# A change to a kernel

A Trainium2 kernel in Tile for eight cores. Each change is traced through the code before it is run; then its result is given, and at the end why.

## The inputs

From the reference program:

~~~python
D_MODEL = 1024
BATCH = 1
SEQ = 1024
DEPTH = 2
GRID_W = 64
CTX_LEN = 256
EPS = 1e-6
F_GROUPS = 4
F_GROUP_DIM = D_MODEL // 16
F_WIDTH = F_GROUPS * F_GROUP_DIM
M_HEADS = 4
M_HEAD_DIM = 3 * D_MODEL // 32
M_WIDTH = M_HEADS * M_HEAD_DIM
M_CHUNK = 64
K_CONV = 5
A_HEADS = 4
A_NOPE = 64
A_ROPE = 32
A_V = 3 * D_MODEL // 32
A_WIDTH = A_HEADS * A_V
Q_LORA = D_MODEL // 4
KV_LORA = D_MODEL // 8
Q_BLOCK = 128
ROPE_THETA = 10000.0
MLP_HIDDEN = 4 * D_MODEL
IN_WIDTHS = (F_WIDTH, M_WIDTH, M_WIDTH, M_WIDTH, M_WIDTH, 4 * M_HEADS, Q_LORA, KV_LORA, A_ROPE)
IN_WIDTH = F_WIDTH + 4 * M_WIDTH + 4 * M_HEADS + Q_LORA + KV_LORA + A_ROPE
MIX_WIDTH = F_WIDTH + M_WIDTH + A_WIDTH
kernel_name = "hybrid_fourier_mlstm_mla_dit_block"
_drawn_inputs = setup_float32
def setup_float32(seed: int = 0) -> dict:
    key = jax.random.key(0)
    ks = jax.random.split(key, 24)
    nrm = lambda k, shape, s: jax.random.normal(k, shape, jnp.float32) * s
    gain = lambda k, shape: 1.0 + 0.02 * jax.random.normal(k, shape, jnp.float32)
    f_bias = jnp.linspace(3.0, 6.0, M_HEADS, dtype=jnp.float32)
    z = jnp.zeros((M_HEADS,), jnp.float32)
    gate_base = jnp.concatenate([z, f_bias, z, f_bias])
    return {
        "x": nrm(ks[0], (BATCH, SEQ, D_MODEL), 1.0),
        "c": nrm(ks[1], (BATCH, D_MODEL), 1.0),
        "ctx": nrm(ks[2], (BATCH, CTX_LEN, D_MODEL), 1.0),
        "c_ctx": nrm(ks[3], (D_MODEL,), 1.0),
        "w_mod": nrm(ks[4], (DEPTH, D_MODEL, 6 * D_MODEL), 0.5 * D_MODEL ** -0.5),
        "b_mod": nrm(ks[5], (DEPTH, 6 * D_MODEL), 0.01),
        "g_norm1": gain(ks[6], (DEPTH, D_MODEL)),
        "g_norm2": gain(ks[7], (DEPTH, D_MODEL)),
        "w_in": nrm(ks[8], (DEPTH, D_MODEL, IN_WIDTH), D_MODEL ** -0.5),
        "b_gates": gate_base[None, :] + nrm(ks[9], (DEPTH, 4 * M_HEADS), 0.1),
        "conv_qk": nrm(ks[10], (DEPTH, K_CONV, 2 * M_WIDTH), K_CONV ** -0.5),
        "g_mlstm": gain(ks[11], (DEPTH, M_WIDTH)),
        "g_q_norm": gain(ks[12], (DEPTH, Q_LORA)),
        "g_kv_norm": gain(ks[13], (DEPTH, KV_LORA)),
        "w_uq": nrm(ks[14], (DEPTH, Q_LORA, A_HEADS * (A_NOPE + A_ROPE)), Q_LORA ** -0.5),
        "w_ukv": nrm(ks[15], (DEPTH, KV_LORA, A_HEADS * (A_NOPE + A_V)), KV_LORA ** -0.5),
        "w_out": nrm(ks[16], (DEPTH, MIX_WIDTH, D_MODEL), MIX_WIDTH ** -0.5),
        "w_up": nrm(ks[17], (DEPTH, D_MODEL, MLP_HIDDEN), D_MODEL ** -0.5),
        "w_down": nrm(ks[18], (DEPTH, MLP_HIDDEN, D_MODEL), MLP_HIDDEN ** -0.5),
        "g_final": gain(ks[19], (D_MODEL,)),
    }
def setup_float32(seed=0):
    import zlib
    import numpy as np
    out = dict(_drawn_inputs(seed))
    spreads = {}
    factors = {'ctx': 3.681,
     'g_norm1': 8.0,
     'g_norm2': 4.488,
     'g_mlstm': 8.0,
     'g_q_norm': 8.0,
     'g_kv_norm': 8.0,
     'g_final': 2.858}
    for name, (base, spread) in spreads.items():
        noise = np.random.default_rng([zlib.crc32(name.encode()), seed]).standard_normal(out[name].shape)
        drawn = base * np.exp(spread * noise) if base else spread * noise
        out[name] = __import__('jax').numpy.asarray(drawn.astype(out[name].dtype))
    for name, factor in factors.items():
        out[name] = (out[name] * factor).astype(out[name].dtype)
    return out
def setup_inputs():
    return {k: jnp.asarray(v).astype(jnp.bfloat16) for k, v in setup_float32(0).items()}
~~~

## The kernel

This version passes the check below. Parts that the changes do not touch are left out, as marked.

~~~python
import ml_dtypes
import numpy as np
import concourse.bass as bass
from concourse import mybir
BF = mybir.dt.bfloat16
F32 = mybir.dt.float32
F16 = mybir.dt.float16
ACT = mybir.ActivationFunctionType
ALU = mybir.AluOpType
AX = mybir.AxisListType
GROUPS = [list(range(8))]
NPBF = ml_dtypes.bfloat16
# ... lines 13 to 16 left out
RING = 10
# ... lines 18 to 28 left out
def _tables():
# ... lines 30 to 69 left out
    inc = np.zeros((8, 2, 8, 16), np.float32)
# ... lines 71 to 88 left out
def kernel(tc, ins, outs):
# ... lines 90 to 93 left out
    with tc.sbuf_pool(name="const", bufs=1) as cp, tc.sbuf_pool(name="wts", bufs=1) as wp, \
# ... lines 95 to 99 left out
        def gather(pairs, pattern_sizes, ns):
            with tc.collective(replica_groups=GROUPS, shared_outs=[d for d, _, _, _ in pairs], sems=1) as cc:
                (recv,) = cc.sems
                for dst, src, kind, pat in pairs:
                    cc.remote_dma_broadcast_einops(dst, src, remote_sem=recv, sizes=pattern_sizes, **{kind: pat})
                cc.wait_inc(recv, 16 * len(pairs), acquire=[d for d, _, _, _ in pairs], expected_ns=ns)
        stage = cp.tile([128, 128], BF, name="stage")
        xcin = kp.tile([128, 2, 1024], BF, name="xcin", tag="pfa")
# ... lines 108 to 113 left out
        gmb = cp.tile([128, 2, 384], BF, name="gmb")
# ... lines 115 to 129 left out
        def chunk(src, lo, hi):
            t_ = wp.tile([128, 8, 512], BF, name="wch", tag="wch", bufs=RING)
# ... lines 132 to 156 left out
        def w_load(l):
            a_ = wp.tile([128, 2, 384], BF, name="w_uq%d" % l, tag="w_uq")
            gated(nc.sync.dma_start(out=a_[:], in_=ins["w_uq"][l].rearrange("(k p) n -> p k n", p=128)))
            w_uq.append(a_)
            a_ = wp.tile([128, 640], BF, name="w_ukv%d" % l, tag="w_ukv")
            gated(nc.sync.dma_start(out=a_[:], in_=ins["w_ukv"][l]))
            w_ukv.append(a_)
        def late_loads2(i_):
            gate_on[0] = i_
            win[0] += [chunk(ins["w_in"][0], lo, hi) for lo, hi in WIN[5:]]
            gated(nc.sync.dma_start(out=gmb[:], in_=ins["g_mlstm"][:, :].partition_broadcast(128)))
# ... lines 168 to 174 left out
        rope, inc, hsel = pc32[:, 0:32], pc32[:, 32:288], pc32[:, 288:292]
# ... lines 176 to 200 left out
        FS = cp.tile([128, 8, 17], F32, name="FS")
        nc.vector.memset(FS[:, :, 0:1], 0.0)
# ... lines 203 to 215 left out
        nc.scalar.activation(th[:], vec[:, 0:16], ACT.Tanh, scale=0.5)
        nc.scalar.preload_act_table_set("natural_log_exp_and_others")
        sc_ = cp.tile([128, 16], F32, name="sc_")
        nc.vector.scalar_tensor_tensor(out=sc_[:], in0=th[:], scalar=1.0, in1=vec[:, 0:16], op0=ALU.add, op1=ALU.mult)
# ... lines 220 to 226 left out
        nc.gpsimd.tensor_tensor(out=diagw[0][:], in0=ident[0:96, None, 0:96].to_broadcast([96, 40, 96]),
                                in1=cw[:, 0:40, None].to_broadcast([96, 40, 96]), op=ALU.mult)
# ... lines 229 to 237 left out
        def modulation(l):
# ... lines 239 to 243 left out
            modi[0] = nc.vector.tensor_tensor(out=mine[:], in0=pm[:, 0:12].rearrange("p (i w) -> p i w", w=2),
                                    in1=vec[:, 56 + l * 6:62 + l * 6, None].to_broadcast([128, 6, 2]), op=ALU.add)
            every = cp.tile([128, 8, 6, 2], F32, name="modall%d" % l)
            gather([(every[:], mine[:], "repeat", "R p i w -> S p R i w")], None, 2500)
# ... lines 248 to 253 left out
        def rsqrt(dst, src, shape):
            n_, f_ = shape
            nc.scalar.activation(dst, src, ACT.Ln, bias=eps_t[0:n_])
            nc.scalar.activation(dst, dst, ACT.Exp, scale=-0.5)
        def norm_stats(TT):
            sq = kp.tile([128, 8, T], BF, name="sq", tag="snd")
            pm = ps()
            for k0, k1 in ((0, 3), (3, 6), (6, 8)):
                nc.scalar.activation(sq[:, k0:k1, 0:TT], xT[:, k0:k1, 0:TT], ACT.Square)
# ... lines 263 to 271 left out
        def norm_mod(l, gcol, shp, scp, TT, warm):
# ... lines 273 to 277 left out
            nc.vector.tensor_scalar(out=A[:], in0=modc[l][:, :, scp * 8:scp * 8 + 8], scalar1=1.0, scalar2=None, op0=ALU.add)
            nc.vector.tensor_tensor(out=A[:], in0=A[:], in1=vec[:, None, gcol:gcol + 8].to_broadcast([128, 2, 8]), op=ALU.mult)
            xn = kp.tile([128, 8, T], F16, name="xn", tag="pfa")
            h = kp.tile([128, 8, T], F16, name="hT", tag="hT")
            for g in range(4):
                nc.vector.tensor_tensor(out=xn[:, g * 2:g * 2 + 2, 0:TT], in0=xT[:, g * 2:g * 2 + 2, 0:TT], in1=rstd[:, None, 0:TT].to_broadcast([128, 2, TT]), op=ALU.mult)
                for k in range(g * 2, g * 2 + 2):
                    segs = [(0, 0, 128)] + ([(1, 128, 160)] if TT > 128 else [])
                    for w, a, b in segs:
                        sh = modc[l][:, w, shp * 8 + k:shp * 8 + k + 1]
                        if w == 0 and k not in (0, 3, 6):
                            nc.scalar.activation(h[:, k, a:b], xn[:, k, a:b], ACT.Identity, scale=A[:, w, k:k + 1], bias=sh)
                        else:
                            (nc.gpsimd if w else nc.vector).tensor_scalar(out=h[:, k, a:b], in0=xn[:, k, a:b], scalar1=A[:, w, k:k + 1], scalar2=sh, op0=ALU.mult, op1=ALU.add)
            return h
        def resid(l, gap, m, src, lat_only):
            segs = [(0, 0, 128)] + ([] if lat_only else [(1, 128, 160)])
            for w, a, b in segs:
                nc.vector.scalar_tensor_tensor(out=xT[:, m, a:b], in0=src[:, a:b], scalar=modc[l][:, w, gap * 8 + m:gap * 8 + m + 1],
                                               in1=xT[:, m, a:b], op0=ALU.mult, op1=ALU.add)
# ... lines 298 to 311 left out
        def prep_keys(l):
            wukT[l] = kp.tile([64, 4, 128], F16, name="wukT", tag="wukT")
            pt = ps(F16)
            for hd in range(4):
                nc.tensor.transpose(pt[0:64, hd * 128:(hd + 1) * 128], wkv_s[l][:, hd * 160:hd * 160 + 64], identh[:])
            nc.scalar.copy(out=wukT[l][:], in_=pt[0:64, 0:512].rearrange("p (h c) -> p h c", h=4))
        ropes = cp.tile([128, 32], F32, name="ropes")
        negmask = cp.tile([128, 256], BF, name="negmask")
        segs = [(0, 0, 128, 128), (1, 128, 160, 32)]
        for l in range(2):
            last = l == 1
            TQ = 128 if last else T
            qsegs = segs[:1] if last else segs
            NW = len(qsegs)
# ... lines 326 to 339 left out
            for b0 in range(0, 8, 3):
                nb = min(3, 8 - b0)
                v_ = pqs[b0 // 3][0:96, 0:nb * T].rearrange("p (b t) -> p b t", b=nb)
                nc.scalar.copy(out=pre[:, b0:b0 + nb, 2:130], in_=v_[:, :, 0:128])
# ... lines 344 to 347 left out
            gather([(E[:, 1:9, :], bnd[:].rearrange("p j b e -> p (j b e)"), "repeat", "R p t -> S p R t")], None, 2500)
# ... lines 349 to 352 left out
            if l == 0:
                nc.vector.tensor_scalar(out=ropes[:], in0=rope, scalar1=ASCALE, scalar2=None, op0=ALU.mult)
                nc.vector.tensor_scalar(out=negmask[:], in0=inc, scalar1=BIG, scalar2=-BIG, op0=ALU.mult, op1=ALU.add)
# ... lines 356 to 358 left out
            for w, a, b, n in segs:
                pj = ps()
                for k in range(8):
                    nc.tensor.matmul(pj[0:n, 0:432], h[:, k, a:b], Wg[:, k, 0:432], start=(k == 0), stop=(k == 7))
                nc.vector.tensor_tensor(out=gat[0:n, w, :], in0=pj[0:n, 0:16], in1=bgb[0:n, l, :], op=ALU.add)
                nc.scalar.activation(junk[0:n, 0:256], pj[0:n, 16:272], ACT.Square, scale=1.0 / 16, accum_out=ssq[0:n, w, 0:1])
                nc.scalar.activation(junk[0:n, 0:128], pj[0:n, 272:400], ACT.Square, scale=float(128 ** -0.5), accum_out=ssq[0:n, w, 1:2])
                pjs.append(pj)
# ... lines 367 to 369 left out
            nc.scalar.activation(ab[:], ab[:], ACT.Exp, scale=-1.0)
# ... lines 371 to 374 left out
            for w, a, b, n in segs[0:1]:
                pj = ps()
                for k in range(8):
                    nc.tensor.matmul(pj[0:n, 0:384], h[:, k, a:b], Wv[:, k, 0:384], start=(k == 0), stop=(k == 7))
                nc.scalar.copy(out=vx[0:n, w, :, 0:96], in_=pj[0:n, 0:384].rearrange("p (h e) -> p h e", h=4))
            for w, a, b, n in segs[1:2]:
                pj = ps()
                for k in range(8):
                    nc.tensor.matmul(pj[0:n, 0:384], h[:, k, a:b], Wv[:, k, 0:384], start=(k == 0), stop=(k == 7))
                nc.scalar.copy(out=vx[0:n, w, :, 0:96], in_=pj[0:n, 0:384].rearrange("p (h e) -> p h e", h=4))
# ... lines 385 to 388 left out
            def load_down(g):
                wd = wp.tile([128, 8, 512], BF, name="wd", tag="wch", bufs=RING)
# ... lines 391 to 403 left out
            def conv_mm(blks_):
                nb = len(blks_)
                pq = ps()
                for j, b_ in enumerate(blks_):
                    for tap in range(5):
                        nc.tensor.matmul(pq[0:96, j * T:j * T + 128], dw[:, tap * 8 + b_, :], pre[:, b_, tap:tap + 128], start=(tap == 0), stop=(tap == 4))
                    for tap in range(5):
                        nc.tensor.matmul(pq[0:96, j * T + 128:(j + 1) * T], dw[:, tap * 8 + b_, :], pre[:, b_, 132 + tap:164 + tap], start=(tap == 0), stop=(tap == 4))
                tq = kp.tile([96, 3 * T], F32, name="tq", tag="tq", bufs=2)
                nc.scalar.activation(tq[:, 0:nb * T], pq[0:96, 0:nb * T], ACT.Tanh)
                return pq, tq
            def conv_silu(blks_, pt_):
# ... lines 416 to 418 left out
                for run in runs:
                    nc.vector.scalar_tensor_tensor(out=qkT[:, run[0]:run[0] + len(run), :].rearrange("p b t -> p (b t)"), in0=tq[:, j * T:(j + len(run)) * T], scalar=1.0,
                                                   in1=pq[0:96, j * T:(j + len(run)) * T], op0=ALU.add, op1=ALU.mult)
                    j += len(run)
            scal = kp.tile([128, 2, 2, 8], F32, name="scal", tag="scal")
            bloc = kp.tile([128, 2, 2, 4], F32, name="bloc", tag="bloc")
            Draw = kp.tile([128, 2, 2, 4], F32, name="Draw", tag="Draw")
            Dsh = kp.tile([128, 2, 2, 4], F32, name="Dsh", tag="Dsh")
            cmT = kp.tile([128, 2, 2, 4], F32, name="cmT", tag="cmT")
            lfs = kp.tile([128, 2, 2, 4], F32, name="lfs", tag="lfs")
            wloc = kp.tile([128, 2, 2, 4], F32, name="wloc", tag="wloc")
            nc.vector.scalar_tensor_tensor(out=lfs[:], in0=fg, scalar=0.0, in1=ab[:], op0=ALU.min, op1=ALU.subtract)
# ... lines 431 to 433 left out
            for w, a, b, n in segs:
                pj = pjs[w]
                cn = kp.tile([128, 416], F16, name="cn", tag="cn", bufs=2)
                nc.vector.tensor_scalar(out=cn[0:n, 0:256], in0=pj[0:n, 16:272], scalar1=rs_[0:n, 2 * w:2 * w + 1], scalar2=None, op0=ALU.mult)
                nc.vector.tensor_scalar(out=cn[0:n, 256:384], in0=pj[0:n, 272:400], scalar1=rs_[0:n, 2 * w + 1:2 * w + 2], scalar2=None, op0=ALU.mult)
                if w == 0:
                    krs = pj[0:n, 400:432].rearrange("p (a f e) -> p a f e", a=2, f=2)
                    cos = rope[0:n, 0:16].rearrange("p (a e) -> p a e", a=2)[:, :, None, :].to_broadcast([n, 2, 2, 8])
                    sin = rope[0:n, 16:32].rearrange("p (a e) -> p a e", a=2)[:, :, None, :].to_broadcast([n, 2, 2, 8])
# ... lines 443 to 447 left out
                    nc.vector.tensor_tensor(out=kro[:, :, 0, :], in0=r1[0:n, :, 0, :], in1=r2[0:n, :, 1, :], op=ALU.subtract)
                    nc.vector.tensor_tensor(out=kro[:, :, 1, :], in0=r2[0:n, :, 0, :], in1=r1[0:n, :, 1, :], op=ALU.add)
                else:
                    nc.vector.tensor_copy(cn[0:n, 384:416], pj[0:n, 400:432])
                cns.append(cn)
# ... lines 453 to 457 left out
            nc.vector.tensor_tensor(out=Draw[:], in0=gv[:, :, :, 0, :].rearrange("p w d h -> p d w h"), in1=pbd, op=ALU.subtract)
            nc.vector.tensor_copy(bloc[:], pbd)
            scv = scal[:].rearrange("p w q (d h) -> p q d w h", d=2)
            nc.vector.tensor_copy(scal[:, :, 0, :], pb[:, 16:32].rearrange("p (w e) -> p w e", w=2))
            nc.vector.tensor_scalar(out=Dsh[:], in0=Draw[:], scalar1=KSCALE_LN, scalar2=None, op0=ALU.add)
            cv = conv_mm((4, 5, 6))
# ... lines 464 to 466 left out
            rw = kp.tile([8, 2, 128], F32, name="rw", tag="pfn")
# ... lines 468 to 472 left out
            nc.vector.tensor_tensor(out=dg[:], in0=ident32[0:8, None, 0:8].to_broadcast([8, 2, 8]), in1=cm[:, :, 127:128].to_broadcast([8, 2, 8]), op=ALU.mult)
# ... lines 474 to 478 left out
            for w, a, b, n in segs:
# ... lines 480 to 484 left out
                nc.scalar.copy(out=cT3[:, :, a:b], in_=pt[:, 0:384].rearrange("p (j t) -> p j t", j=3)[:, :, 0:n])
                nc.scalar.copy(out=krT[:, a:b], in_=pt[0:32, 384:384 + n])
            conv_silu((4, 5, 6), cv)
            cv = conv_mm((7, 0, 1))
# ... lines 489 to 493 left out
            nc.vector.tensor_tensor(out=wloc[:], in0=Dsh[:], in1=scv[:, 1], op=ALU.subtract)
            nc.scalar.activation(wloc[:], wloc[:], ACT.Exp)
            nc.vector.tensor_copy(cmT[:], pb[:, 16:32].rearrange("p (d w h) -> p d w h", d=2, w=2))
            scala = kp.tile([128, 8, 32], F32, name="scala", tag="scala")
            gather([(scala[:], scal[:].rearrange("p w q e -> p (w q e)"), "repeat", "R p t -> S p R t")], None, 2500)
            ckvTa = kp.tile([128, 8, T], F16, name="ckvTa", tag="ckvTa")
            ckvV = kp.tile([128, 8, 128], F16, name="ckvV", tag="ckvV")
            ckvVc = kp.tile([128, 2, 128], F16, name="ckvVc", tag="ckvVc")
            pfa = kp.tile([128, 8, 256], BF, name="pfa", tag="pfa")
            pfc = kp.tile([128, 2, 256], BF, name="pfc", tag="pfc")
            pairs = [(ckvTa[:], cT3[:, 2, :], "repeat", "R p t -> S p R t"), (kr1[0:32], krT[:], "repeat", "R p t -> S p R t"),
                     (ckvV[:], cns[0][:, 256:384], "repeat", "R p t -> S p R t"),
# ... lines 506 to 511 stand in the diff
                pt = ps(BF)
# ... lines 513 to 528 stand in the diff
                    pz = pa.tile([128, 512], F32, name="pz", tag="acc%d" % len(pzs)) if len(pzs) < 3 else ps()
                    for hh in range(2):
                        hd = hp * 2 + hh
                        nc.tensor.matmul(pz[0:96, hh * 196:(hh + 1) * 196], kn[0:n, w, hd, :], wvs[w][0:n, hd].rearrange("p d e -> p (d e)"), start=True, stop=True)
                    pzs[w, hp] = pz
            for w, a, b, n in segs:
                for hp in range(2):
                    pz = pzs[w, hp]
                    for hh in range(2):
                        hd = hp * 2 + hh
                        eng = nc.scalar.copy if hh else nc.vector.tensor_copy
                        eng(out=snd[:, 2 * hd:2 * hd + 2, w], in_=pz[0:96, hh * 196:(hh + 1) * 196].rearrange("p (d v e) -> p v d e", d=2, v=2))
            gather([(rcv[:].rearrange("p r w d e -> p r (w d e)"), snd[:].rearrange("p r w d e -> p r (w d e)"), "rearrange", "R p S f -> S p R f")], None, 2800)
# ... lines 542 to 549 left out
            conv_silu((2, 3), cv)
            qts = []
            for w, a, b, n in qsegs:
                pj = ps()
                for k in range(2):
                    nc.tensor.matmul(pj[0:n, 0:128].rearrange("p (h e) -> p h e", h=4), cT3[:, k, a:b], wq_s[l][:, k, :].rearrange("p (h e) -> p h e", h=4)[:, :, 64:96], start=(k == 0), stop=(k == 1))
                qt = kp.tile([128, 4, 32], F16, name="qt", tag="qt", bufs=2)
                if w == 0:
                    q1 = kp.tile([128, 4, 2, 2, 8], F32, name="q1", tag="t2")
                    q2 = kp.tile([128, 4, 2, 2, 8], F32, name="q2", tag="m1")
                    pr_ = pj[0:n, 0:128].rearrange("p (h x f e) -> p h x f e", h=4, x=2, f=2)
                    qo = qt[0:n].rearrange("p h (x f e) -> p h x f e", x=2, f=2)
                    for ax in range(2):
                        cosb = ropes[0:n, None, None, ax * 8:ax * 8 + 8].to_broadcast([n, 4, 2, 8])
                        sinb = ropes[0:n, None, None, 16 + ax * 8:24 + ax * 8].to_broadcast([n, 4, 2, 8])
                        nc.vector.tensor_tensor(out=q1[0:n, :, ax], in0=pr_[:, :, ax], in1=cosb, op=ALU.mult)
                        nc.vector.tensor_tensor(out=q2[0:n, :, ax], in0=pr_[:, :, ax], in1=sinb, op=ALU.mult)
                        nc.vector.tensor_tensor(out=qo[:, :, ax, 0], in0=q1[0:n, :, ax, 0], in1=q2[0:n, :, ax, 1], op=ALU.subtract)
                        nc.vector.tensor_tensor(out=qo[:, :, ax, 1], in0=q2[0:n, :, ax, 0], in1=q1[0:n, :, ax, 1], op=ALU.add)
                else:
                    nc.scalar.mul(out=qt[0:n].rearrange("p h e -> p (h e)"), in_=pj[0:n, 0:128], mul=ASCALE)
                qts.append(qt)
            qabs_ = kp.tile([128, 640], F16, name="qabs_", tag="qabs")
            qabs = [qabs_[:, 0:512].rearrange("p (h t) -> p h t", h=4), qabs_[:, 512:640].rearrange("p (h t) -> p h t", h=4)]
            for b0, nb in ((0, 3), (3, 1)):
                pq = ps()
                for j in range(nb):
                    nc.tensor.matmul(pq[:, j * T:j * T + TQ], wukT[l][:, b0 + j, :], qn[:, b0 + j, 0:TQ], start=True, stop=True)
                for w, a, b, n in qsegs:
                    nc.scalar.copy(out=qabs[w][:, b0:b0 + nb, :], in_=pq[:, 0:nb * T].rearrange("p (h t) -> p h t", h=nb)[:, :, a:b])
            for w, a, b, n in qsegs:
                qt = qts[w]
                pt = ps(F16)
# ... lines 583 to 598 stand in the diff
                    sv = scala[:].rearrange("p r (w e) -> p e w r", w=2)[:, f + d * 4:f + d * 4 + 4, ::-1, :]
                    if d == 1:
                        sv = sv[:, :, :, ::-1]
                    nc.vector.tensor_copy(dst.rearrange("p e (w r) -> p e w r", w=2), sv)
            PX = kp.tile([128, 8, 17], F32, name="PX", tag="PX")
            nc.vector.tensor_tensor_scan(PX[:].rearrange("p a b -> p (a b)"), reset, FS[:].rearrange("p a b -> p (a b)"), 0.0, ALU.mult, ALU.add)
            dj = kp.tile([128, 8, 16], F32, name="dj", tag="dj")
            nc.vector.tensor_tensor(out=dj[:], in0=MX[:], in1=PX[:, :, 0:16], op=ALU.subtract)
            t1 = kp.tile([128, 2, 16, 4], F32, name="t1", tag="t1")
            nc.vector.tensor_tensor(out=t1[:], in0=dj[:].rearrange("p (d h) q -> p d q h", d=2), in1=hsel[:, None, None, :].to_broadcast([128, 2, 16, 4]), op=ALU.mult)
            djh = kp.tile([128, 2, 16], F32, name="djh", tag="djh")
            nc.vector.tensor_reduce(out=djh[:], in_=t1[:], axis=AX.X, op=ALU.add)
            for d in range(2):
                nc.vector.tensor_tensor_scan(Gp[:, d, 1:17], djh[:, d], djh[:, d], 0.0, ALU.max, ALU.max)
            nc.vector.tensor_tensor(out=ee[:, 0, :, 1:17], in0=Gp[:, :, 0:16], in1=Gp[:, :, 1:17], op=ALU.subtract)
            nc.vector.tensor_tensor(out=ee[:, 1, :, 1:17], in0=djh[:], in1=Gp[:, :, 1:17], op=ALU.subtract)
            nc.scalar.activation(ee[:, :, :, 1:17], ee[:, :, :, 1:17], ACT.Exp)
# ... lines 616 to 621 stand in the diff
            def fold_weigh(d):
                for w, base in ((1, 1), (0, 9)):
                    src = rcv[:, :, w, d, :] if d == 0 else rcv[:, ::-1, w, d, :]
                    i_ = nc.vector.tensor_tensor(out=Cw[:, d, :, base:base + 8], in0=src.rearrange("p r e -> p e r"), in1=ee[0:96, 1, d, None, base:base + 8].to_broadcast([96, 49, 8]), op=ALU.mult)
                return i_
            def fold_scan(d):
                nc.vector.tensor_tensor_scan(S[:, d].rearrange("p e q -> p (e q)"), eb[:, d].rearrange("p e q -> p (e q)"), Cw[:, d].rearrange("p e q -> p (e q)"), 0.0, ALU.mult, ALU.add)
            def send_prefix(d):
                for w in range(NW):
                    base = 8 - 8 * w
                    sv = S[:, d, :, base:base + 8].rearrange("p e r -> p r e")
                    i_ = nc.scalar.copy(out=snd2[:, :, w, d, :], in_=sv if d == 0 else sv[:, ::-1, :])
                return i_
            def exchange_prefixes():
                gather([(rcv2[:, :, 0:NW].rearrange("p r w d e -> p r (w d e)"), snd2[:, :, 0:NW].rearrange("p r w d e -> p r (w d e)"), "rearrange", "R p S f -> S p R f")], None, 2800)
# ... lines 637 to 640 left out
            def diag(w, a, b, n):
# ... lines 642 to 645 left out
                for d in range(2):
                    pe_ = ps()
                    pev = pe_[0:n, :].rearrange("p (h t) -> p h t", h=4)[:, :, 0:n]
                    nc.tensor.matmul(pev, ident[0:n, 0:n], mneg[0:n, d, None, 0:n].to_broadcast([n, 4, n]), start=True, stop=False, skip_group_check=True)
                    for hd in range(4):
                        nc.tensor.matmul(pe_[0:n, hd * 128:hd * 128 + n], ident32[0:8, w * 4 + hd:w * 4 + hd + 1].to_broadcast([8, n]), cmrow[d][:, 0:n], start=False, stop=True, skip_group_check=True)
                    ew = kp.tile([128, 4, 128], BF, name="ew", tag="pT", bufs=2)
                    for hd in range(4):
                        nc.scalar.activation(ew[0:n, hd, 0:n], pe_[0:n, hd * 128:hd * 128 + n], ACT.Exp, scale=-1.0, bias=Dsh[0:n, d, w, hd:hd + 1])
                    ews.append((PT, pst, d, ew))
                PTs.append(PT)
# ... lines 657 to 659 left out
            diag(*segs[0])
            sgs = {}
            sig = kp.tile([128, 2, 384], BF, name="sig", tag="sig")
            def gate_mm(w, a, b, n):
                pj = ps()
                for k in range(8):
                    nc.tensor.matmul(pj[0:n, 0:384], h[:, k, a:b], Wo[:, k, 0:384], start=(k == 0), stop=(k == 7))
                sgs[w] = kp.tile([128, 384], F32, name="sg", tag="sg", bufs=2)
                nc.scalar.activation(sgs[w][0:n, :], pj[0:n, 0:384], ACT.Tanh, scale=0.5)
# ... lines 669 to 678 left out
            def scores(hd):
                pks[hd] = []
                for g, (o, nn) in enumerate(KEYS):
# ... lines 682 to 684 left out
                    pks[hd].append(pk)
            def softmax(hd):
                for g, (o, nn) in enumerate(KEYS):
                    nc.vector.tensor_reduce(out=mx[:, hd, g:g + 1], in_=pks[hd][g][:, 0:nn], axis=AX.X, op=ALU.max)
                nc.vector.tensor_reduce(out=nm[:, hd:hd + 1], in_=mx[:, hd, :], axis=AX.X, op=ALU.max, negate=True)
                P = kp.tile([128, 1280], F16, name="P", tag="tq", bufs=2)
                for g, (o, nn) in enumerate(KEYS):
                    nc.scalar.activation(P[:, o:o + nn], pks[hd][g][:, 0:nn], ACT.Exp, bias=nm[:, hd:hd + 1], accum_out=sums[:, hd, g:g + 1])
                Ps[hd] = P
            def keys_first(hd):
                pT = kp.tile([128, 10, 128], F16, name="pT", tag="wv", bufs=2)
# ... lines 696 to 707 left out
            def expand(w, po_, n):
                ocT = kp.tile([128, 4, 128], F16, name="ocT", tag="ocT", bufs=2)
                nc.scalar.copy(out=ocT[:, :, 0:n], in_=po_[:, 0:4 * n].rearrange("p (h t) -> p h t", h=4))
# ... lines 711 to 714 left out
            def attend_lat_fin():
                rc = kp.tile([128, 4], F32, name="rc", tag="rc")
                nc.vector.tensor_reduce(out=rc[:], in_=sums[:], axis=AX.X, op=ALU.add)
                nc.vector.reciprocal(out=rc[:], in_=rc[:])
# ... lines 719 to 721 left out
            def attend_ctx_scores():
                pk = ps()
                nc.tensor.matmul(pkview(pk, 2), qabs[1].rearrange("p h t -> p (h t)"), keyset(ckvTa, 2), start=True, stop=False)
                nc.tensor.matmul(pkview(pk, 2), qr[1].rearrange("p h t -> p (h t)"), keyset(kr1, 2), start=False, stop=True)
                nmc = kp.tile([128, 1], F32, name="nmc", tag="nmc")
                sc = kp.tile([128, 1], F32, name="sc", tag="sc")
                Pc = kp.tile([128, 256], F16, name="Pc", tag="Pc")
                nc.vector.tensor_reduce(out=nmc[:], in_=pk[:, 0:256], axis=AX.X, op=ALU.max, negate=True)
                nc.scalar.activation(Pc[:], pk[:, 0:256], ACT.Exp, bias=nmc[:], accum_out=sc[:])
                nc.vector.reciprocal(out=sc[:], in_=sc[:])
                nc.vector.tensor_scalar(out=Pc[:], in0=Pc[:], scalar1=sc[:], scalar2=None, op0=ALU.mult)
                cx["P"] = Pc
            def attend_ctx():
# ... lines 735 to 738 left out
                nc.scalar.copy(out=pTc[:], in_=pt[:, 0:256].rearrange("p (i t) -> p i t", i=2))
# ... lines 740 to 743 left out
            def attend_out(w, a, b, n, rc):
                ya = kp.tile([128, 4, 96], BF, name="ya", tag="qn")
                pyv = at[w][0:n, 0:384].rearrange("p (h e) -> p h e", h=4)
                if w == 0:
                    nc.vector.tensor_tensor(out=ya[0:n], in0=pyv, in1=rc[0:n, :, None].to_broadcast([n, 4, 96]), op=ALU.mult)
# ... lines 749 to 754 left out
                nc.scalar.copy(out=yT[:, 5:8, a:b], in_=pt[:, 0:384].rearrange("p (j t) -> p j t", j=3)[:, :, 0:n])
            yT = kp.tile([128, 8, T], BF, name="yT", tag="pre")
            def fourier_a(w, a, b, n):
                ZT = kp.tile([128, 2, 256], BF, name="ZT", tag="ZT")
                pz = ps()
                for cb_ in range(2):
                    nk = 8 if w == 0 else 2
                    for k in range(nk):
                        if w == 0:
                            u, F_ = pfa[:, k, cb_ * 128:(cb_ + 1) * 128], dft[:, k, :]
                        else:
                            u, F_ = pfc[:, k, cb_ * 128:(cb_ + 1) * 128], dftc[:, k, :]
                        nc.tensor.matmul(pz[:, cb_ * 256:cb_ * 256 + 2 * n], u, F_, start=(k == 0), stop=(k == nk - 1))
                nc.scalar.copy(out=ZT[:, :, 0:2 * n], in_=pz[:].rearrange("p (c t) -> p c t", c=2)[:, :, 0:2 * n])
                return (ZT,)
            def fourier_b(w, a, b, n, ZT):
                py = ps()
                for cb_ in range(2):
                    nc.tensor.matmul(py[:, cb_ * 128:cb_ * 128 + n], f64[:, 0, :], ZT[:, cb_, 0:n], start=True, stop=False)
                    nc.tensor.matmul(py[:, cb_ * 128:cb_ * 128 + n], f64[:, 1, :], ZT[:, cb_, n:2 * n], start=False, stop=True)
                nc.scalar.copy(out=yT[:, 0:2, a:b], in_=py[:, 0:256].rearrange("p (c t) -> p c t", c=2)[:, :, 0:n])
            def inter_(w, a, b, n):
                for hp in range(2):
                    pi = ps()
                    for hh in range(2):
                        hd = hp * 2 + hh
                        for d in range(2):
                            nc.tensor.matmul(pi[0:n, (hh * 2 + d) * 98:(hh * 2 + d + 1) * 98].rearrange("p (v e) -> p v e", v=2), qkT[:, hd, a:b], rcv2[:, 2 * hd:2 * hd + 2, w, d, :], start=True, stop=True)
                    for i in range(4):
                        hd, d = hp * 2 + i // 2, i % 2
                        nc.vector.scalar_tensor_tensor(out=loc[0:n, w, hd, d], in0=pi[0:n, i * 98:i * 98 + 97], scalar=aa[0:n, 1, d, w, hd:hd + 1],
                                                       in1=loc[0:n, w, hd, d], op0=ALU.mult, op1=ALU.add)
# ... lines 787 to 791 left out
            def loc_(w, a, b, n):
                PT = PTs[w]
                for hp in range(2):
                    pl = ps()
                    for hh in range(2):
                        hd = hp * 2 + hh
                        for d in range(2):
                            nc.tensor.matmul(pl[0:n, (hh * 2 + d) * 97:(hh * 2 + d + 1) * 97], PT[0:n, hd, d, 0:n], vx[0:n, w, hd, 0:97], start=True, stop=True)
                    av0 = aa[0:n, 0, :, w, hp * 2:hp * 2 + 2].rearrange("p d h -> p h d")
                    if w == 0:
                        nc.vector.tensor_tensor(out=loc[0:n, w, hp * 2:hp * 2 + 2], in0=pl[0:n, 0:388].rearrange("p (h d e) -> p h d e", h=2, d=2),
                                                in1=av0[:, :, :, None].to_broadcast([n, 2, 2, 97]), op=ALU.mult)
# ... lines 804 to 809 stand in the diff
            gate_on[0] = fw_i
            if wout is None:
                wout = load_wout()
            load_up(0)
# ... lines 814 to 819 stand in the diff
            if not last:
                gate_mm(*qsegs[1])
            scores(2)
            softmax(2)
            send_prefix(0)
            weigh(0)
            keys_first(1)
            gate_on[0] = send_prefix(1)
            exchange_prefixes()
            scores(3)
            softmax(3)
            fa_ = fourier_a(*qsegs[0])
            weigh(1)
            keys_first(2)
            if not last:
                diag(*segs[1])
                diag_mult(*segs[1])
            fourier_b(*qsegs[0], *fa_)
# ... lines 838 to 907 stand in the diff
                nc.vector.tensor_tensor(out=ym[0:n].rearrange("p (h e) -> p h e", h=4), in0=hms[w][0:n], in1=hrr[0:n, 4 * w:4 * w + 4, None].to_broadcast([n, 4, 96]), op=ALU.mult)
                pt = ps(BF)
                for j in range(3):
                    nc.tensor.transpose(pt[:, j * 128:j * 128 + n], ym[0:n, j * 128:(j + 1) * 128], ident[0:n, 0:n])
                nc.scalar.copy(out=yT[:, 2:5, a:b], in_=pt[:, 0:384].rearrange("p (j t) -> p j t", j=3)[:, :, 0:n])
            out_proj((2, 3, 4), False, True)
            for m in range(8):
                resid(l, 2, m, acc[m // 3][:, (m % 3) * T:(m % 3 + 1) * T], last)
            h2 = norm_mod(l, 32 + l * 8, 3, 4, TQ, 5)
            acc = [pa.tile([128, 512], F32, name="acc%d" % i, tag="acc%d" % i) for i in range(3)]
            def mlp_up(g):
                hids[g] = kp.tile([128, 4, T], BF, name="hid", tag="wv", bufs=2)
# ... lines 920 to 923 left out
                for jp in range(2):
                    pu = pus[jp]
                    rl = kp.tile([128, 2, T], F32, name="rl", tag="tq", bufs=2)
# ... lines 927 to 934 left out
            for g in range(8):
# ... lines 936 to 940 left out
                if l == 0:
# ... lines 942 to 946 left out
                    if g == 3:
                        prep_attn(1)
                        prep_keys(1)
                    if g == 6:
                        modulation_done(1)
                    if g == 0:
                        diagw.append(wp.tile([96, 40, 96], BF, name="diagw", tag="diagw"))
                    for c_ in range(g * 5, g * 5 + 5):
                        nc.scalar.mul(out=diagw[1][:, c_, :], in_=ident[0:96, 0:96], mul=cw[:, 40 + c_:41 + c_])
            if last:
                gfb = kp.tile([128, 1024], BF, name="gfb", tag="PT0")
                nc.sync.dma_start(out=gfb[:], in_=ins["g_final"][:].partition_broadcast(128))
            for m in range(8):
                resid(l, 5, m, acc[m // 3][:, (m % 3) * T:(m % 3 + 1) * T], last)
# ... lines 961 to 964 left out
        for g in range(2):
# ... lines 966 to 968 left out
            nc.scalar.activation(sq2[:], pt[:], ACT.Square, scale=1.0 / 32, accum_out=s2[:, g:g + 1])
            pts.append(pt)
        rf = kp.tile([128, 1], F32, name="rf", tag="nmc")
        nc.vector.tensor_tensor(out=rf[:], in0=s2[:, 0:1], in1=s2[:, 1:2], op=ALU.add)
        rsqrt(rf[:], rf[:], (128, 1))
        fas = []
        for g in range(2):
            nc.vector.scalar_tensor_tensor(out=fo[:, g * 512:(g + 1) * 512], in0=pts[g][:], scalar=rf[:], in1=gfb[:, g * 512:(g + 1) * 512], op0=ALU.mult, op1=ALU.mult)
            fas.append(wp.tile([128, 8, 512], BF, name="fa", tag="wch", bufs=RING))
        with tc.collective(replica_groups=GROUPS, shared_outs=[f_[:] for f_ in fas], sems=2) as cc:
            for g in range(2):
                cc.remote_dma_broadcast_einops(fas[g][:], fo[:, g * 512:(g + 1) * 512], remote_sem=cc.sems[g], repeat="R p t -> S p R t")
# ... lines 981 to 984 left out
~~~

## The check

Each version is built for the chip and then run in the instruction-level simulator with its race detector on. The run must end, and the outputs must be finite and agree with the reference within bounds. A version can fail by a data race, a semaphore race, a deadlock, NaN or inf, wrong values, a read of memory that it has not written, or a refusal by the build. The simulator fills memory that was never written with NaN and refuses most reads of bytes that still belong to an earlier tile. Tile gives a tile its slot at its first write; tiles of one tag take their slots in the order in which the code first writes them, while other ready work may be reordered; a deadlock over slots is found when the kernel is built.

## Change 1, to the kernel above

~~~diff
--- before.py
+++ after.py
@@ -506,6 +506,7 @@
                      (ckvVc[:], cns[1][0:32, 256:384], "repeat", "R (i p) t -> S (R p) i t")]
             gather(pairs, {"i": 2}, 4000)
             conv_silu((7, 0, 1), cv)
+            cv = conv_mm((2, 3))
             snd = kp.tile([96, 8, 2, 2, 49], BF, name="snd", tag="snd")
             rcv = kp.tile([96, 8, 2, 2, 49], BF, name="rcv", tag="rcv")
             for w, a, b, n in segs:
@@ -513,16 +514,15 @@
                 for hd in range(4):
                     nc.tensor.transpose(pt[0:n, hd * 96:(hd + 1) * 96], qkT[:, 4 + hd, a:b], ident[0:96, 0:96])
                 nc.scalar.copy(out=kn[0:n, w].rearrange("p h e -> p (h e)"), in_=pt[0:n, 0:384])
-            if l == 0:
-                prep_keys(0)
-                nc.vector.tensor_scalar(out=gmb[:], in0=gmb[:], scalar1=0.5, scalar2=None, op0=ALU.mult)
-            cv = conv_mm((2, 3))
             wvs = []
             for w, a, b, n in segs:
                 wv = kp.tile([128, 4, 2, 98], BF, name="wv", tag="wv", bufs=2)
                 for d in range(2):
                     nc.vector.tensor_tensor(out=wv[0:n, :, d, :], in0=vx[0:n, w], in1=wloc[0:n, d, w, :, None].to_broadcast([n, 4, 98]), op=ALU.mult)
                 wvs.append(wv)
+            if l == 0:
+                prep_keys(0)
+                nc.gpsimd.tensor_scalar(out=gmb[:], in0=gmb[:], scalar1=0.5, scalar2=None, op0=ALU.mult)
             pzs = {}
             for w, a, b, n in segs:
                 for hp in range(2):
@@ -583,16 +583,13 @@
                 for hd in range(4):
                     nc.tensor.transpose(pt[0:32, hd * 128:hd * 128 + n], qt[0:n, hd, :], identh[0:n, 0:n])
                 nc.scalar.copy(out=qr[w][0:32], in_=pt[0:32, 0:512].rearrange("p (h t) -> p h t", h=4)[:, :, 0:n])
+            pjf = []
             pfn = kp.tile([128, 2, 256], BF, name="pfn", tag="pfn")
             for w, a, b, n in segs:
                 pj = ps()
                 for k in range(8):
                     nc.tensor.matmul(pj[0:n, 0:256], h[:, k, a:b], Wf[:, k, 0:256], start=(k == 0), stop=(k == 7))
-                nc.scalar.copy(out=pfn[0:n, w, :], in_=pj[0:n, 0:256])
-            pairs = [(pfa[:], pfn[:, 0, :], "repeat", "R p t -> S p R t")]
-            if not last:
-                pairs.append((pfc[:], pfn[0:32, 1, :], "repeat", "R (i p) t -> S (R p) i t"))
-            gather(pairs, {"i": 2}, 4000)
+                pjf.append(pj)
             MX = kp.tile([128, 8, 16], F32, name="MX", tag="MX")
             for d in range(2):
                 for f, dst in ((0, FS[:, d * 4:d * 4 + 4, 1:17]), (8, MX[:, d * 4:d * 4 + 4, :])):
@@ -616,6 +613,20 @@
             eb = kp.tile([96, 2, 49, 17], F32, name="eb", tag="eb")
             for d in range(2):
                 nc.scalar.copy(out=eb[:, d], in_=ee[0:96, 0, d, None, :].to_broadcast([96, 49, 17]))
+            m01 = inc[:, 0:NW * 128].rearrange("p (w a b) -> p w a b", w=NW, a=8)
+            mng = negmask[:, 0:NW * 128].rearrange("p (w a b) -> p w a b", w=NW, a=8)
+            t2 = kp.tile([128, 2, 8, 16], F32, name="t2", tag="t2")
+            G = kp.tile([128, 2, 8], F32, name="G", tag="G")
+            mi = kp.tile([128, 2, 8], F32, name="mi", tag="mi")
+            nc.gpsimd.tensor_tensor(out=t2[:, 0:NW], in0=dj[:, None].to_broadcast([128, NW, 8, 16]), in1=mng, op=ALU.add)
+            t3 = kp.tile([128, 2, 8, 16], F32, name="t3", tag="m1")
+            nc.gpsimd.tensor_tensor(out=t3[:, 0:NW], in0=FS[:, None, :, 1:17].to_broadcast([128, NW, 8, 16]), in1=m01, op=ALU.mult)
+            for w, a, b, n in segs:
+                nc.scalar.copy(out=pfn[0:n, w, :], in_=pjf[w][0:n, 0:256])
+            pairs = [(pfa[:], pfn[:, 0, :], "repeat", "R p t -> S p R t")]
+            if not last:
+                pairs.append((pfc[:], pfn[0:32, 1, :], "repeat", "R (i p) t -> S (R p) i t"))
+            gather(pairs, {"i": 2}, 4000)
             S = kp.tile([96, 2, 49, 17], BF, name="S", tag="S")
             snd2 = kp.tile([96, 8, 2, 2, 49], BF, name="snd2", tag="snd")
             rcv2 = kp.tile([96, 8, 2, 2, 49], BF, name="rcv2", tag="rcv")
@@ -804,6 +815,25 @@
                     else:
                         for i in range(4):
                             nc.scalar.mul(out=loc[0:n, w, hp * 2 + i // 2, i % 2], in_=pl[0:n, i * 97:(i + 1) * 97], mul=aa[0:n, 0, i % 2, w, hp * 2 + i // 2:hp * 2 + i // 2 + 1])
+            hms = {}
+            hr = kp.tile([128, 2, 4], F32, name="hr", tag="hr")
+            hrr = kp.tile([128, 8], F32, name="hrr", tag="hrr")
+            nc.vector.memset(hr[:, 1, :], 1.0)
+            def combine(w, a, b, n):
+                eng = nc.gpsimd if w else nc.vector
+                den = kp.tile([128, 4, 2], F32, name="den", tag="den", bufs=2)
+                hm = kp.tile([128, 4, 96], F32, name="hm", tag="inter", bufs=2)
+                hq = kp.tile([128, 4, 96], F32, name="hq", tag="sg", bufs=2)
+                nc.vector.scalar_tensor_tensor(out=den[0:n], in0=loc[0:n, w, :, :, 96], scalar=-1.0, in1=loc[0:n, w, :, :, 96], op0=ALU.mult, op1=ALU.max)
+                nc.vector.tensor_tensor(out=den[0:n], in0=den[0:n], in1=aa[0:n, 2, :, w, :].rearrange("p d h -> p h d"), op=ALU.max)
+                nc.vector.reciprocal(out=den[0:n], in_=den[0:n])
+                eng.tensor_tensor(out=hq[0:n], in0=loc[0:n, w, :, 0, 0:96], in1=den[0:n, :, 0, None].to_broadcast([n, 4, 96]), op=ALU.mult)
+                eng.tensor_tensor(out=hm[0:n], in0=loc[0:n, w, :, 1, 0:96], in1=den[0:n, :, 1, None].to_broadcast([n, 4, 96]), op=ALU.mult)
+                eng.tensor_tensor(out=hm[0:n], in0=hm[0:n], in1=hq[0:n], op=ALU.add)
+                for hd in range(4):
+                    nc.scalar.activation(hq[0:n, hd, :], hm[0:n, hd, :], ACT.Square, scale=float(96 ** -0.5), accum_out=hr[0:n, w, hd:hd + 1])
+                eng.tensor_tensor(out=hm[0:n], in0=hm[0:n], in1=sig[0:n, w, :].rearrange("p (h e) -> p h e", h=4), op=ALU.mult)
+                hms[w] = hm
             scores(0)
             softmax(0)
             fold_scan(1)
@@ -814,6 +844,17 @@
             load_down(0)
             gate_mm(*qsegs[0])
             diag_mult(*segs[0])
+            nc.vector.tensor_reduce(out=G[:, 0:NW], in_=t2[:, 0:NW], axis=AX.X, op=ALU.max)
+            nc.vector.tensor_reduce(out=mi[:, 0:NW], in_=t3[:, 0:NW], axis=AX.X, op=ALU.add)
+            nc.vector.scalar_tensor_tensor(out=mi[:, 0:NW], in0=G[:, 0:NW], scalar=0.0, in1=mi[:, 0:NW], op0=ALU.max, op1=ALU.add)
+            miv = mi[:].rearrange("p w (d h) -> p d w h", d=2)[:, :, 0:NW]
+            Mt = kp.tile([128, 2, 2, 4], F32, name="Mt", tag="Mt")
+            aa = kp.tile([128, 3, 2, 2, 4], F32, name="aa", tag="aa")
+            nc.vector.tensor_tensor(out=Mt[:, :, 0:NW], in0=cmT[:, :, 0:NW], in1=miv, op=ALU.max)
+            nc.vector.tensor_tensor(out=aa[:, 0, :, 0:NW], in0=cmT[:, :, 0:NW], in1=Mt[:, :, 0:NW], op=ALU.subtract)
+            nc.vector.tensor_tensor(out=aa[:, 1, :, 0:NW], in0=miv, in1=Mt[:, :, 0:NW], op=ALU.subtract)
+            nc.vector.tensor_tensor(out=aa[:, 2, :, 0:NW], in0=bloc[:, :, 0:NW], in1=Mt[:, :, 0:NW], op=ALU.add)
+            nc.vector.tensor_scalar(out=aa[:, 2, :, 0:NW], in0=aa[:, 2, :, 0:NW], scalar1=-1.0, scalar2=80.0, op0=ALU.mult, op1=ALU.min)
             scores(1)
             softmax(1)
             keys_first(0)
@@ -838,70 +879,32 @@
             loc = kp.tile([128, 2, 4, 2, 97], F32, name="loc", tag="eb")
             for w, a, b, n in qsegs:
                 sg = sgs[w]
-                nc.vector.scalar_tensor_tensor(out=sig[0:n, w, :], in0=sg[0:n, :], scalar=1.0, in1=gmb[0:n, l, :], op0=ALU.add, op1=ALU.mult)
-            m01 = inc[:, 0:NW * 128].rearrange("p (w a b) -> p w a b", w=NW, a=8)
-            mng = negmask[:, 0:NW * 128].rearrange("p (w a b) -> p w a b", w=NW, a=8)
-            t2 = kp.tile([128, 2, 8, 16], F32, name="t2", tag="t2")
-            G = kp.tile([128, 2, 8], F32, name="G", tag="G")
-            mi = kp.tile([128, 2, 8], F32, name="mi", tag="mi")
-            nc.vector.tensor_tensor(out=t2[:, 0:NW], in0=dj[:, None].to_broadcast([128, NW, 8, 16]), in1=mng, op=ALU.add)
-            nc.vector.tensor_reduce(out=G[:, 0:NW], in_=t2[:, 0:NW], axis=AX.X, op=ALU.max)
-            t3 = kp.tile([128, 2, 8, 16], F32, name="t3", tag="t2")
-            nc.vector.tensor_tensor(out=t3[:, 0:NW], in0=FS[:, None, :, 1:17].to_broadcast([128, NW, 8, 16]), in1=m01, op=ALU.mult)
-            nc.vector.tensor_reduce(out=mi[:, 0:NW], in_=t3[:, 0:NW], axis=AX.X, op=ALU.add)
-            nc.vector.scalar_tensor_tensor(out=mi[:, 0:NW], in0=G[:, 0:NW], scalar=0.0, in1=mi[:, 0:NW], op0=ALU.max, op1=ALU.add)
-            miv = mi[:].rearrange("p w (d h) -> p d w h", d=2)[:, :, 0:NW]
-            Mt = kp.tile([128, 2, 2, 4], F32, name="Mt", tag="Mt")
-            aa = kp.tile([128, 3, 2, 2, 4], F32, name="aa", tag="aa")
-            nc.vector.tensor_tensor(out=Mt[:, :, 0:NW], in0=cmT[:, :, 0:NW], in1=miv, op=ALU.max)
-            nc.vector.tensor_tensor(out=aa[:, 0, :, 0:NW], in0=cmT[:, :, 0:NW], in1=Mt[:, :, 0:NW], op=ALU.subtract)
-            nc.vector.tensor_tensor(out=aa[:, 1, :, 0:NW], in0=miv, in1=Mt[:, :, 0:NW], op=ALU.subtract)
-            nc.vector.tensor_tensor(out=aa[:, 2, :, 0:NW], in0=bloc[:, :, 0:NW], in1=Mt[:, :, 0:NW], op=ALU.add)
-            nc.vector.tensor_scalar(out=aa[:, 2, :, 0:NW], in0=aa[:, 2, :, 0:NW], scalar1=-1.0, scalar2=80.0, op0=ALU.mult, op1=ALU.min)
+                nc.gpsimd.scalar_tensor_tensor(out=sig[0:n, w, :], in0=sg[0:n, :], scalar=1.0, in1=gmb[0:n, l, :], op0=ALU.add, op1=ALU.mult)
+            if not last:
+                attend_ctx_scores()
+                fc_ = fourier_a(*qsegs[1])
             for q in range(3):
                 nc.scalar.activation(aa[:, q, :, 0:NW], aa[:, q, :, 0:NW], ACT.Exp)
             loc_(*qsegs[0])
             weigh(2)
+            if not last:
+                loc_(*qsegs[1])
+                fourier_b(*qsegs[1], *fc_)
             keys_first(3)
+            if not last:
+                inter_(*qsegs[1])
+                combine(*qsegs[1])
             inter_(*qsegs[0])
-            if not last:
-                attend_ctx_scores()
             weigh(3)
             rc = attend_lat_fin()
             attend_out(*qsegs[0], rc)
             if not last:
-                fourier_b(*qsegs[1], *fourier_a(*qsegs[1]))
-                loc_(*qsegs[1])
-                inter_(*qsegs[1])
                 attend_ctx()
                 attend_out(*qsegs[1], rc)
+            combine(*qsegs[0])
             acc = [pa.tile([128, 512], F32, name="acc%d" % i, tag="acc%d" % i) for i in range(3)]
             out_proj((0, 1, 5, 6, 7), True, False)
             nc.scalar.preload_act_table_set("natural_log_exp_and_others")
-            dens, hms, hqs = {}, {}, {}
-            for w, a, b, n in qsegs:
-                dens[w] = kp.tile([128, 4, 2], F32, name="den", tag="den", bufs=2)
-                hms[w] = kp.tile([128, 4, 96], F32, name="hm", tag="inter", bufs=2)
-                hqs[w] = kp.tile([128, 4, 96], F32, name="hq", tag="sg", bufs=2)
-            for w, a, b, n in qsegs:
-                nc.vector.scalar_tensor_tensor(out=dens[w][0:n], in0=loc[0:n, w, :, :, 96], scalar=-1.0, in1=loc[0:n, w, :, :, 96], op0=ALU.mult, op1=ALU.max)
-            for w, a, b, n in qsegs:
-                nc.vector.tensor_tensor(out=dens[w][0:n], in0=dens[w][0:n], in1=aa[0:n, 2, :, w, :].rearrange("p d h -> p h d"), op=ALU.max)
-            for w, a, b, n in qsegs:
-                nc.vector.reciprocal(out=dens[w][0:n], in_=dens[w][0:n])
-            for w, a, b, n in qsegs:
-                eng = nc.gpsimd if w else nc.vector
-                eng.tensor_tensor(out=hqs[w][0:n], in0=loc[0:n, w, :, 0, 0:96], in1=dens[w][0:n, :, 0, None].to_broadcast([n, 4, 96]), op=ALU.mult)
-                eng.tensor_tensor(out=hms[w][0:n], in0=loc[0:n, w, :, 1, 0:96], in1=dens[w][0:n, :, 1, None].to_broadcast([n, 4, 96]), op=ALU.mult)
-                eng.tensor_tensor(out=hms[w][0:n], in0=hms[w][0:n], in1=hqs[w][0:n], op=ALU.add)
-            hr = kp.tile([128, 2, 4], F32, name="hr", tag="hr")
-            hrr = kp.tile([128, 8], F32, name="hrr", tag="hrr")
-            nc.vector.memset(hr[:, 1, :], 1.0)
-            for w, a, b, n in qsegs:
-                for hd in range(4):
-                    nc.scalar.activation(hqs[w][0:n, hd, :], hms[w][0:n, hd, :], ACT.Square, scale=float(96 ** -0.5), accum_out=hr[0:n, w, hd:hd + 1])
-            for w, a, b, n in qsegs:
-                (nc.gpsimd if w else nc.vector).tensor_tensor(out=hms[w][0:n], in0=hms[w][0:n], in1=sig[0:n, w, :].rearrange("p (h e) -> p h e", h=4), op=ALU.mult)
             rsqrt(hrr[:, 0:4 * NW], hr[:, 0:NW].rearrange("p w h -> p (w h)"), (128, 4 * NW))
             for w, a, b, n in qsegs:
                 ym = kp.tile([128, 384], BF, name="ym", tag="ym1" if w else "kn")
~~~

### Trace

1. Hunks in order.
 - H1: `cv = conv_mm((2, 3))` moves to just after `conv_silu((7, 0, 1), cv)`. It touches one `ps()` bank and tag `tq` (bufs 2).
 - H2: `prep_keys(0)` and the `gmb` halving move behind the `wv` loop, and the halving goes to `nc.gpsimd`.
 - H3: the two `pj` projections stay in PSUM as `pjf`.
 - H4: `t2` and `t3` are made on GpSimd, with `t3` moved from tag `t2` to `m1`. The `pfn` copies and the pfa/pfc gather follow them.
 - H5: `hr`, `hrr` and a new `combine` are placed before `scores(0)`.
 - H6: the reductions, `Mt` and `aa` follow `diag_mult(*segs[0])`.
 - H7: `sig` goes to GpSimd, the context work is reordered, two `combine` calls are added, and the old block is removed.

2. H1, data. Do the transposes still get their inputs? They read `qkT[:, 4 + hd, a:b]`, blocks 4 to 7. Those blocks are written by `conv_silu((4, 5, 6), cv)` and `conv_silu((7, 0, 1), cv)`, both still earlier. The third conv reads `pre` and `dw` only. `tq` goes (4,5,6), (7,0,1), (2,3): the third takes the first's slot, whose reader is `conv_silu((4, 5, 6), cv)`, already earlier in the code.

3. H1, PSUM. Could the longer-held `pq` form a slot cycle? From `conv_mm((2, 3))` to its `conv_silu` come two `pt` tiles, the `prep_keys` tile at l=0, and the fourth `pz` (the first three use acc0 to acc2). Lines 542 to 549 are left out. By data, `conv_silu((2, 3), cv)` needs only the conv matmuls and the Tanh into `tq`, none of which waits on a later bank. A tile wanting that bank waits on that `conv_silu`. No cycle follows from the printed lines.

4. H2. `gmb` is an SBUF bf16 tile filled by `gated(nc.sync.dma_start(out=gmb[:], ...))`, and halved only under `if l == 0`. Its reader is the `sig` line, far later and also on GpSimd. Halved once, it serves both layers, since both rows of `gmb[:]` are covered. `wukT[0]` has its first read in the `qabs` matmuls, still after `prep_keys(0)`. GpSimd has no PSUM operand here; the copy inside `prep_keys` remains on ScalarE.

5. H3 and H4, the held projections. Between the `pjf` matmuls and the copies, the printed lines contain no other `ps()` call: `MX`, `PX`, `dj`, `djh`, `Gp`, `ee` and `eb` are all SBUF. The copies sit behind the `ee` Exp and the `eb` copies in code. Those wait on `scala`, whose gather stands well earlier. Does the gather now wait on something that waits on it? `pfa` is first read by `fourier_a`, after `exchange_prefixes()`, and nothing in `eb` reads it. The collective order remains scala, ckv, rcv, pfa, rcv2 on every core.
 At l=0, w=0 copies 128 rows from `pjf[0]` and w=1 copies 32 rows from `pjf[1]`; the pairs read `pfn[:, 0, :]` and `pfn[0:32, 1, :]`, exactly those rows. At l=1 only the first pair is sent. The earlier `rw` user of tag `pfn` belongs to the first half of the layer.

6. H4, masks on GpSimd. `dj` is [128,8,16], broadcast to [128,NW,8,16]. `mng` is `negmask[:, 0:NW*128]`, written at l=0. `t3` reads `FS[:, None, :, 1:17]`, written this layer by the `dst` copies, and `inc`. Everything is SBUF, and the access patterns match the removed VectorE lines. The Trainium skill's GPSIMD page warns that consecutive Pool instructions do not order the cores against each other. Does that matter? Neither operation reads the other's output, and each core works on its own partitions.
 Tag `t2`: `q1` came before, read by the `qo` operations. Tag `m1`: `q2` came before, with the same readers. Both are finished with before `t2` and `t3` in code. `t3` is 2*8*16*4 = 1024 bytes against 512 for `q2`, so a growth of at most 512 bytes; the total cannot be formed. Splitting the tag is in fact necessary: both tiles are now live together until the two reductions.

7. H6. The names `G`, `mi`, `t2` and `t3` are bound in H4. `G[:, 0:NW]` reduces [128,NW,8,16] over X, and `mi` likewise; `miv` views [128,d,NW,h]. `cmT` and `bloc` were written before the scala gather. `aa[:, 0..2]` are written for w < NW, and the Exp over the same w follows in H7 before `loc_`. At l=1 only w=0 is touched and only w=0 is read. A later tile in tags `t2` or `m1` would wait for reductions that depend only on VectorE and finished GpSimd work. The bodies of `diag_mult` and part of `diag` are left out.

8. H5, closure names. `combine` mentions `loc`, `aa`, `sig`, `hr` and `hms`. The first call is after `loc = kp.tile(...)`, `aa = ...` and the `sig` loop. `dens` and `hqs` vanish; the remaining lines shown use `hms` and `hrr`, both bound.

9. Slots in `combine` at l=0. Tag `sg` (2 slots) goes sgs[0], sgs[1], hq(w=1), hq(w=0). Both `sg` readers are the `sig` operations, earlier in code. Tag `inter` (2 slots) goes hm(1), hm(0), both held until the `ym` products. Would a tile of tag `inter` made inside `inter_(*qsegs[0])` come between them? The printed body updates `loc` directly from `pi`; lines 787 to 791 are left out, so nothing printed stands between. At l=1 there is one tile of each.

10. `combine` data. `combine(1)` follows `loc_(1)` then `inter_(1)`, so `loc[0:32,1]` is complete; `combine(0)` follows `inter_(0)`. Does it see exponentiated `aa`? The `for q in range(3)` Exp precedes `loc_(*qsegs[0])`. Rows 32 to 127 of `hr[:, 1, :]` hold 1.0 from the memset, now earlier, and the accumulators overwrite rows 0 to 31 afterwards. `rsqrt` reads all 128 rows of w=0, all written by `combine(0)`. Multiplying `hm` by `sig` after Square reads the unscaled `hm` keeps the old order. On GpSimd, add after two products reads the same partitions that the same core wrote, n = 32 rows from 0.

11. H7, context order. `attend_ctx_scores()` stores `cx["P"]`, used by `attend_ctx()` later. `fourier_a(1)` takes the single `ZT` tag after `fourier_b(0)` has read it, and `fourier_b(1)` follows it. `loc_(1)` reads `PTs[1]`, appended by `diag(*segs[1])` before. `loc` shares tag `eb` with the `eb` tile, whose readers are the two scans, both earlier. `out_proj` comes after both `fourier_b` and both `attend_out`.

12. One new form is `nc.gpsimd.scalar_tensor_tensor` for `sig`: `sg` fp32, `gmb` bf16, output bf16, all SBUF. The skill page closes the PSUM question, since no operand is PSUM. On whether GpSimd accepts this two-operator form the Trainium skill does not say; the printed lines otherwise give GpSimd only `tensor_tensor` and `tensor_scalar`. That leaves a residual chance of a refusal.

13. Weighing. No printed line yields a stale read, a cycle or a changed value. The riskiest new access is the early `combine(*qsegs[1])`, with `hq` taking an `sg` slot; the `sig` loop before it and the `aa` Exp loop close it. A refusal of the GpSimd `scalar_tensor_tensor` ranks first among what is left, ahead of a slot cycle through unseen `inter` or PSUM users. The forecast is a pass.

Verdict before the run: it passes the check (chance of passing: 77 in 100).

### Result

The version was refused by the build.

~~~text
ValueError: I-1126: Engine Pool is invalid for TensorScalarPtr instruction. Must be DVE. A scalar_tensor_tensor runs only on the Vector engine (DVE), and the compiler refuses the program. Use nc.vector.scalar_tensor_tensor
~~~

## Trying a fix

Step 12 of the trace named this risk. The refusal of TensorScalarPtr on engine Pool is the `sig` line, the only scalar_tensor_tensor the change hands to `nc.gpsimd`; the printed `den` and `mi` ones already use `nc.vector`. That one operation has to run on the Vector engine.

~~~diff
--- before.py
+++ after.py
@@ -880,5 +880,5 @@
             for w, a, b, n in qsegs:
                 sg = sgs[w]
-                nc.gpsimd.scalar_tensor_tensor(out=sig[0:n, w, :], in0=sg[0:n, :], scalar=1.0, in1=gmb[0:n, l, :], op0=ALU.add, op1=ALU.mult)
+                nc.vector.scalar_tensor_tensor(out=sig[0:n, w, :], in0=sg[0:n, :], scalar=1.0, in1=gmb[0:n, l, :], op0=ALU.add, op1=ALU.mult)
             if not last:
                 attend_ctx_scores()
~~~

The removed code ran this very operation on VectorE with the same operands, so the refusal ends. `sig` now reads a `gmb` halved on GpSimd, across engines, and Tile adds that wait; no tile or slot is added. The refusal may have hidden a slot cycle through left-out users of PSUM or of tag `inter`, or a second refusal. The printed lines show neither, so a pass is likely. Chance of passing: 84 in 100.

The patched version passed the check.

The run confirms that the refusal was the only failure the check found: with `sig` on `nc.vector` the version passed, though the patched version was not run on a chip. The patch cures the fault and gives up one part of the change, the `sig` work on GpSimd. By the printed forms, `nc.gpsimd.tensor_scalar` adding 1.0 to `sg`, then `nc.gpsimd.tensor_tensor` multiplying by `gmb`, could keep it there; that is untried.

## Why change 1 failed

The rule is one of instruction and engine: a scalar_tensor_tensor belongs to the Vector engine alone, wherever its operands lie. It comes from the build's message. Before the change `sig` was made on `nc.vector` with the same operands, and that protected it. Shapes and slots play no part, and since `sig`, `sg` and `gmb` are all SBUF tiles, the PSUM ban on GpSimd is not what bites.

On a chip. The build refuses this version, so no program exists and nothing reaches a chip.

The trace in hindsight. Step 12 reached the right line and stopped there: it cleared the memory spaces and left the engine question as "a residual chance of a refusal". Step 13 ranked that first among the residual risks and still forecast a pass. The forecast rested on the engine accepting the form, which no printed line showed.

The printed code hinted the other way. Every other printed `scalar_tensor_tensor` is on `nc.vector`. Inside the new `combine`, `eng` may be GpSimd and carries `tensor_tensor` calls, yet the first `den` line is written `nc.vector.scalar_tensor_tensor` whichever engine `eng` is. That is a hint and not proof, since the next `den` line is a `tensor_tensor` and is also written on `nc.vector`.

Step 6 also overstated: splitting tag `t2` is not shown to be "necessary", as one shared slot would first of all make `t3` wait for the reduction of `t2`. The pass of the patched version does not settle that, since it keeps the split.

To carry over. When a change moves an instruction from nc.vector to nc.gpsimd, check that the engine accepts that instruction as well as that its operands avoid PSUM: scalar_tensor_tensor is refused on GpSimd, while the patched version's tensor_tensor and tensor_scalar calls there are accepted.
